# A change to a kernel

A Trainium2 kernel in raw Bass. Each change is traced through the code before it is run; then its result is given, and at the end why.

## The inputs

From the reference program:

~~~python
D_MODEL = 1024
BATCH = 1
SEQ = 256
DEPTH = 2
CTX_LEN = 256
GRID_W = 64
RMS_EPS = 1e-6
L2_EPS = 1e-6
ROPE_THETA = 10000.0
Q_BLOCK = 128
HEAD_DIM = 64
ATTN_SCALE = HEAD_DIM ** -0.5
DIFF_HEADS = 4
DIFF_V_DIM = 2 * HEAD_DIM
GQA_Q_HEADS = 8
GQA_KV_HEADS = 2
GQA_REP = GQA_Q_HEADS // GQA_KV_HEADS
DIFF_QK_W = DIFF_HEADS * 2 * HEAD_DIM
DIFF_V_W = DIFF_HEADS * DIFF_V_DIM
GQA_Q_W = GQA_Q_HEADS * HEAD_DIM
GQA_KV_W = GQA_KV_HEADS * HEAD_DIM
ATTN_SPLIT_IDX = (DIFF_QK_W, 2 * DIFF_QK_W, 2 * DIFF_QK_W + DIFF_V_W,
                  2 * DIFF_QK_W + DIFF_V_W + GQA_Q_W,
                  2 * DIFF_QK_W + DIFF_V_W + GQA_Q_W + GQA_KV_W)
ATTN_IN_W = 2 * DIFF_QK_W + DIFF_V_W + GQA_Q_W + 2 * GQA_KV_W
ATTN_OUT_W = DIFF_V_W + GQA_Q_W
GDN_HEADS = 8
GDN_HEAD_DIM = 128
GDN_W = GDN_HEADS * GDN_HEAD_DIM
GDN_CONV_K = 4
GDN_CONV_LEFT = 2
GDN_CHUNK = 64
GDN_IN_W = 4 * GDN_W + 4 * GDN_HEADS
FFN_HIDDEN = -(-8 * D_MODEL // (3 * 256)) * 256
~~~

The reference program's inputs, by name, type and shape:

~~~text
x: float32 [1, 256, 1024]
c: float32 [1, 1024]
ctx: float32 [1, 256, 1024]
c_ctx: float32 [1024]
ada_w: float32 [2, 1024, 6144]
ada_b: float32 [2, 6144]
norm_g: float32 [2, 4, 1024]
attn_w_in: float32 [1, 1024, 2304]
attn_w_out: float32 [1, 1024, 1024]
diff_lambda: float32 [1, 4, 64]
diff_subln_g: float32 [1, 128]
gqa_qk_g: float32 [1, 2, 64]
gdn_w_in: float32 [1, 1024, 4128]
gdn_conv_w: float32 [1, 4, 3072]
gdn_a_log: float32 [1, 2, 8]
gdn_dt_bias: float32 [1, 2, 8]
gdn_norm_g: float32 [1, 128]
gdn_w_out: float32 [1, 1024, 1024]
ffn_w_gate_up: float32 [2, 1024, 5632]
ffn_w_down: float32 [2, 2816, 1024]
~~~

## The kernel

This version passes the check below. Parts that the changes do not touch are left out, as marked.

~~~python
from contextlib import ExitStack
import numpy as np
import concourse.bass as bass
from concourse import mybir
F32 = mybir.dt.float32
F32R = mybir.dt.float32r
BF16 = mybir.dt.bfloat16
ALU = mybir.AluOpType
ACT = mybir.ActivationFunctionType
AXIS_X = mybir.AxisListType.X
P = 128
D = 1024
KT = D // P
CTX, LAT = 256, 256
# ... lines 15 to 20 left out
DIFF_HEADS = 4
GQA_HEADS = 8
# ... lines 23 to 28 left out
GH = 8
# ... lines 30 to 41 left out
def shape_tables():
# ... lines 43 to 55 left out
    ang = np.where((d < HEAD // 2)[:, None], rows[None, :], cols[None, :]) * freq[d % 16][:, None]
# ... lines 57 to 83 left out
QKV_STEPS = ([("gk", 0), ("gv", 0)] + [("dk", t) for t in range(4)] + [("dv", t) for t in range(4)]
             + [("dq", t) for t in range(4)] + [("gq", t) for t in range(4)])
ATT_UNITS = [(head, qb) for head in range(DIFF_HEADS + GQA_HEADS) for qb in range(T // P)]
QK_TILES = [s for s in QKV_STEPS if s[0] not in ("gv", "dv")]
V_TILES = [s for s in QKV_STEPS if s[0] in ("gv", "dv")]
NORMED = [u for u, s in enumerate(QK_TILES) if s[0] in ("gk", "gq")]
GDN_STEPS = ([("ab", 0)] + [("k", h) for h in range(GH)] + [("v", h) for h in range(GH)]
             + [("q", h) for h in range(GH)] + [("z", h) for h in range(GH)])
CONV_TILES = [s for s in GDN_STEPS if s[0] in "kvq"]
# ... lines 93 to 95 left out
def stat_at(n):
    return [u for u in NORMED if QKV_STEPS.index(QK_TILES[u]) == n - 1]
def rotate_at(n):
    return [u for u, s in enumerate(QK_TILES) if QKV_STEPS.index(s) == n - (2 if u in NORMED else 1)]
def maps_of(head):
    if head < DIFF_HEADS:
        return [(head, 0, 1 + head), (head, 1, 1 + head)]
    g, r = divmod(head - DIFF_HEADS, GQA_HEADS // GQA_KV)
    return [(DIFF_HEADS + r, g, 0)]
def map_no(n, m):
    pairs = min(n, DIFF_HEADS * 4)
    return n + pairs + m
def keys_of(qb):
    return T if qb >= CTX // P else CTX
def scan_chunk(d, step):
    return step if d == 0 else (1, 0, 3, 2)[step]
# ... lines 112 to 125 stand in the diff
    before = [n // ADA_ROUNDS - 1] if n % ADA_ROUNDS == 0 and n and n - 1 not in flush else []
    return before, [n // ADA_ROUNDS] if n in flush else []
def stream():
    out = [("ada", n) for n in ada_after("start", 0)]
    for n, (kind, t) in enumerate(QKV_STEPS):
        out += [("qkv", kind, t)] + [("ada", a) for a in ada_after("qkv", n)]
    for n in range(len(ATT_UNITS)):
        out += [("ada", a) for a in ada_after("att", n)]
    out += [("attout", m) for m in range(KT)]
    for layer in range(2):
        if layer:
            out += [("gdn", kind, t) for kind, t in GDN_STEPS] + [("gdnout", m) for m in range(KT)]
        for n in range(2 * FT):
            out += [("gate", layer, n)] + [("ada", a) for a in ada_after(f"gate{layer}", n)]
        for m in range(KT):
            out += [("down", layer, m, part) for part in range(3)]
            out += [("ada", a) for a in ada_after(f"down{layer}", m)]
    return out
def backbone(nc, x, c, ctx, c_ctx, ada_w, ada_b, norm_g, attn_w_in, attn_w_out, diff_lambda,
             diff_subln_g, gqa_qk_g, gdn_w_in, gdn_conv_w, gdn_a_log, gdn_dt_bias, gdn_norm_g,
             gdn_w_out, ffn_w_gate_up, ffn_w_down, tables, levels, out):
    with ExitStack() as stack:
# ... lines 148 to 157 left out
        N_RAW, N_SPLIT = 8, 3
# ... lines 159 to 164 left out
        w_raw = [place(f"w_raw{n}", [KT, P]) for n in range(N_RAW)]
        w_lo = [at(f"w_lo{n}", [KT, P], F32R, W_BASE + n * KT * P * 4) for n in range(N_RAW)]
# ... lines 167 to 258 left out
        raw_in = [sem(f"raw_in{n}") for n in range(N_RAW)]
# ... lines 260 to 278 left out
        gate_decay = sem("gate_decay")
        norm_sq, normed = sem("norm_sq"), sem("normed")
        tri_gates, diffs_ready = sem("tri_gates"), sem("diffs_ready")
        attn_raw, attn_ready, u_ready, vb_ready = sem("attn_raw"), sem("attn_ready"), sem("u_ready"), sem("vb_ready")
        z_ready = sem("z_ready")
        read_sq, read32 = sem("read_sq"), sem("read32")
        out_stored = sem("out_stored")
        chunks = stream()
        if LAST_SUB < 2:
            chunks = [k for k in chunks if k[0] == "ada" or k[0] in ("qkv", "attout") or k[1] == 0]
# ... lines 289 to 294 stand in the diff
            landed.append((landed[n - N_RAW] if n >= N_RAW else 0) + 16 * (2 if key[:2] == ("qkv", "gq") else 1))
        def raw_slot(key):
            return w_raw[where[key] % N_RAW]
        def wait_raw(eng, key):
            eng.wait_ge(raw_in[where[key] % N_RAW], landed[where[key]])
        def wait_product(eng, job):
            eng.wait_ge(products_done, done_at[job])
        def wait_evacuated(eng, job):
            bank, turn = turn_of[job]
            eng.wait_ge(evacuated[bank], turn)
# ... lines 305 to 308 left out
        def chunk_shape(key):
            if key[0] == "down":
                a, b = DOWN_PARTS[key[3]]
                return b - a, P
            return KT, 2 * 2 * GH if key[:2] == ("gdn", "ab") else P
# ... lines 314 to 350 left out
        LAT_CHUNK = CTX // CHUNK
# ... lines 352 to 354 left out
        def conv_step(n):
            return CONV_TILES.index(GDN_STEPS[n]) if 0 <= n < len(GDN_STEPS) and GDN_STEPS[n] in CONV_TILES else None
# ... lines 357 to 373 left out
        def core_steps(p):
            build, scan = [], []
            if p < HEAD_PAIRS:
                ahead = 2
                for c in range(CHUNKS + ahead):
                    build += [("R", p, c)] * (c < CHUNKS) + [("G", p, c - ahead)] * (c >= ahead)
# ... lines 380 to 382 left out
            if p:
                for step in range(CHUNKS):
                    scan += [(job, p - 1, step) for job, there in
                             (("KS", step > 0), ("VN", True), ("O", step >= LAT_CHUNK), ("S", step < CHUNKS - 1))
# ... lines 387 to 406 left out
        def gdn_tensor(pe, take, finish, project, to_tokens):
            def step(n):
                kind, h = GDN_STEPS[n]
                key = ("gdn", kind, h)
                project(key, key, CTX if kind in "qz" else 0, 2 if n == 0 else None, chunk_shape(key)[1])
                if n == 1:
                    wait_evacuated(pe, ("gdn", "ab", 0))
# ... lines 414 to 423 left out
            for n in range(len(GDN_STEPS) + 1):
                if n < len(GDN_STEPS):
                    step(n)
                u = conv_step(n - CONV_LAG)
                if u is not None and CONV_TILES[u][0] == "v":
# ... lines 429 to 524 left out
                read_head(h)
        def gdn_scalar(act, link, split_to, rstd, preload_logs):
            def square(e):
                tile, width = norm_tile(e)
                if e >= 2:
                    act.wait_ge(normed, e - 1)
                act.wait_ge(conv_silu, len(CONV_TILES))
                nc.scalar.activation(gdn_sq[:, e % 2, 0:width], tile, ACT.Square).then_inc(norm_sq, 1)
            act.wait_ge(pads_ready, 1)
            for n in range(len(GDN_STEPS) + 1):
# ... lines 535 to 541 stand in the diff
                        job = ("ab_turned", 0)
                        act.wait_ge(gate_pre, 1)
                        b = bank(job)[:, 0:16 * GH].rearrange("p (c n) -> p c n", c=CHUNKS)[:, :, 2 * GH:4 * GH]
                        release(nc.scalar.activation(beta_g, b, ACT.Sigmoid), job)
                        link(nc.scalar.activation(gates[:, 2], gates[:, 2], ACT.Exp))
                        nc.scalar.activation(alog_row, alog_row, ACT.Exp)
                        nc.scalar.activation(gates[:, 2], gates[:, 2], ACT.Ln, bias=one).then_inc(gate_exp, 1)
                    elif kind == "z":
                        release(nc.scalar.activation(z_fm[:, h, :], bank(key)[:, CTX:T], ACT.Copy), key)
                    else:
# ... lines 552 to 559 left out
                if u is not None:
# ... lines 561 to 591 left out
            for p in range(HEAD_PAIRS + 1):
# ... lines 593 to 595 left out
                for job in core_steps(p):
# ... lines 597 to 599 left out
                    elif kind == "R":
                        act.wait_ge(diffs_ready, p * CHUNKS + c + 1)
                        rows = units(bank(job))
                        for unit in range(4):
                            last = nc.scalar.activation(t_mat[c][:, unit, :], rows[:, unit, :], ACT.Relu,
                                                        bias=gate_cols(neg_cum, c, unit, p))
                        link(last)
# ... lines 607 to 612 left out
                        for d in range(2):
                            last = nc.scalar.activation(el[:, p % 2, c, 2 * d:2 * d + 2],
                                                        rows[:, 2 * d:2 * d + 2, end_col(d)], ACT.Exp)
                        release(last, job)
                    elif kind in ("Z", "TT"):
                        wait_product(act, job)
                        if job[2] > 1:
                            wait_product(act, ("W", p, job[2] - 1, c))
                        release(nc.scalar.activation((z_mat if kind == "Z" else t_mat)[c], units(bank(job)), ACT.Copy),
                                job)
                    elif kind == "VN":
                        wait_product(act, job)
                        nc.scalar.activation(v_new, units(bank(job)), ACT.Copy)
                        cc = [scan_chunk(unit // 2, c) for unit in range(4)]
                        for unit in range(4):
                            last = nc.scalar.activation(v_end[:, unit, :], bank(job)[:, unit * P:(unit + 1) * P],
# ... lines 629 to 635 stand in the diff
            def read_head(h):
                wait_evacuated(dve, ("osum", h))
                if h == 0:
                    dve.wait_ge(z_ready, 1)
                if h >= 2:
                    dve.wait_ge(o_lo_ready, KT + h - 1)
                link(nc.vector.scalar_tensor_tensor(out=read_t[:, h % 2, :], in0=o_fm[:, h, :],
                                                    scalar=colsA[:, R_GDN:R_GDN + 1], in1=read_squares[:, h % 2, :],
                                                    op0=ALU.mult, op1=ALU.mult))
                nc.vector.tensor_tensor(read_t[:, h % 2, :], read_t[:, h % 2, :], z_fm[:, h, :],
                                        ALU.mult).then_inc(read32, 1)
                dve.wait_ge(read32, h + 1)
# ... lines 648 to 654 stand in the diff
                    wait_product(dve, ("vt", h))
                    release(nc.vector.tensor_copy(v_tok[:, :, h, :], units(bank(("vt", h)))), ("vt", h))
                u = conv_step(n)
                if n == 0:
                    job = ("ab_turned", 0)
                    wait_product(dve, job)
                    rows = lambda ap: ap.unsqueeze(1).to_broadcast([P, CHUNKS, 2 * GH])
                    link(nc.vector.tensor_tensor(gates[:, 0], bank(job)[:, 0:16 * GH].rearrange(
                        "p (c n) -> p c n", c=CHUNKS)[:, :, 0:2 * GH], rows(dt_row), ALU.add))
                    nc.vector.tensor_scalar(gates[:, 1], gates[:, 0], 0.0, None, ALU.max)
# ... lines 665 to 681 left out
                if u is not None:
                    kind, h = CONV_TILES[u]
                    wait_evacuated(dve, ("gdn", kind, h))
# ... lines 685 to 709 left out
            for job in [job for p in range(HEAD_PAIRS + 1) for job in core_steps(p)]:
# ... lines 711 to 717 left out
                if kind == "R":
                    for unit in range(4):
                        last = nc.vector.tensor_scalar(u_of(p, c)[:, unit, :], units(bank(job))[:, unit, :],
                                                       gate_cols(cum_g, c, unit, p), 0.0, ALU.subtract, ALU.min)
                    last.then_inc(diffs_ready, 1)
                elif kind == "G":
# ... lines 724 to 727 left out
                    if c >= LAT_CHUNK:
                        for d in range(2):
                            pair = slice(2 * d, 2 * d + 2)
                            last = nc.vector.tensor_tensor(attn_of(p, c - LAT_CHUNK, pair), g[:, 2:4, :],
                                                           u_of(p, c)[:, pair, :], ALU.mult)
                        last.then_inc(attn_raw, 1)
                    for unit in range(4):
                        last = nc.vector.scalar_tensor_tensor(
                            out=n_mat[c][:, unit, :], in0=g[:, unit % 2, :], scalar=gate_cols(beta_g, c, unit, p),
                            in1=t_mat[c][:, unit, :], op0=ALU.mult, op1=ALU.mult)
                    release(last, job)
# ... lines 739 to 745 left out
                elif kind == "KS":
                    dve.wait_ge(vb_ready, p * CHUNKS + c + 1)
                    cc = [scan_chunk(unit // 2, c) for unit in range(4)]
                    for unit in range(4):
                        last = nc.vector.scalar_tensor_tensor(
# ... lines 751 to 753 left out
                    release(last, job)
                elif kind == "S" and c == 0:
                    release(nc.vector.tensor_copy(state, units(bank(job))), job)
                elif kind == "S":
                    cc = [scan_chunk(unit // 2, c) for unit in range(4)]
                    for unit in range(4):
                        last = nc.vector.scalar_tensor_tensor(
                            out=state[:, unit, :], in0=state[:, unit, :], scalar=el[:, p % 2, cc[unit], unit:unit + 1],
                            in1=bank(job)[:, unit * P:(unit + 1) * P], op0=ALU.mult, op1=ALU.add)
                    release(last, job)
                else:
                    if c > LAT_CHUNK:
                        wait_evacuated(dve, ("O", p, c - 1))
                    for d in range(2):
                        at_ = (scan_chunk(d, c) - LAT_CHUNK) * CHUNK
                        dst = o_fm[:, 2 * p:2 * p + 2, at_:at_ + CHUNK]
                        src = units(bank(job))[:, 2 * d:2 * d + 2, :]
                        if c == LAT_CHUNK:
                            last = nc.vector.tensor_copy(dst, src)
# ... lines 773 to 779 stand in the diff
            pool.wait_ge(x_updated, 2 * KT)
            for n in range(2):
                nc.gpsimd.memset(conv_in[n][:, :, 0:2], 0.0)
                last = nc.gpsimd.memset(conv_in[n][:, :, CTX + 2:CTX + 3], 0.0)
            last.then_inc(pads_ready, 1)
            def split_head(h):
                pool.wait_ge(o_hi_ready, KT + h + 1)
                split_o(h, read_t[:, h % 2, :], CTX)
            def scale_values(p, s):
                for unit in range(4):
                    last = nc.gpsimd.tensor_scalar(v_beta[:, s % 2, unit, :],
# ... lines 791 to 793 left out
                last.then_inc(vb_ready, 1)
            for p in range(HEAD_PAIRS + 1):
                for c in range(CHUNKS if p < HEAD_PAIRS else 0):
                    if p:
                        wait_product(pool, ("Z", p - 1, LEVELS - 1, c))
                    elif c == 0:
                        wait_product(pool, ("gdn", "z", GH - 1))
                    for unit in range(4):
                        last = nc.gpsimd.tensor_scalar(n_mat[c][:, unit, :], tri[unit // 2],
                                                       gate_cols(log_decay, c, unit, p), one, ALU.mult, ALU.mult)
                    last.then_inc(tri_gates, 1)
# ... lines 805 to 807 left out
                for kind, q, *rest in core_steps(p):
                    c = rest[-1] if rest else None
                    if kind == "G" and c >= LAT_CHUNK:
# ... lines 811 to 819 left out
                        for d in range(2):
                            part = attn_of(p, c - LAT_CHUNK, slice(2 * d, 2 * d + 2))
                            last = nc.gpsimd.tensor_tensor(part, part, tri[d].unsqueeze(1).to_broadcast([P, 2, P]),
                                                           ALU.mult)
                        last.then_inc(attn_ready, 1)
# ... lines 825 to 836 left out
        def _(pe):
# ... lines 838 to 857 left out
            def ada(ids):
                for n in ids:
# ... lines 860 to 865 left out
                    wait_raw(pe, ("ada", n))
                    w = raw_slot(("ada", n)).rearrange("p (t a) m -> p t (a m)", t=ADA_TILES)
# ... lines 868 to 872 left out
                    finish(m, ("ada", n))
                    for group in after:
                        turn_rows(group)
            def three(dst, stationary, moving, kk, first, last, before=None):
                for k in kk:
                    if before:
                        before(k)
                    for a, b in ((0, 0), (0, 1), (1, 0)):
                        m = nc.tensor.matmul(dst, stationary(a, k), moving(b, k),
                                             start=(first and k == kk[0] and a == b == 0),
                                             stop=(last and k == kk[-1] and a == 1))
                return m
            def weights(key):
                n = split_no[key]
                pe.wait_ge(w_hi_ready, n + 1)
                pe.wait_ge(w_lo_ready, n + 1)
                slot = (w_hi[n % N_SPLIT], w_lo[where[key] % N_RAW])
                return lambda part, k: slot[part][:, k, :]
            def h_waits(i):
                return None if i is None else (lambda k: pe.wait_ge(h_ready, i * KT + k + 1))
# ... lines 893 to 920 left out
            def out_project(i, name, base):
                for m in range(KT):
                    if m == 0:
                        pe.wait_ge(o_hi_ready, base)
                        pe.wait_ge(o_lo_ready, base)
                    project((name, m), ("y", i, m), first_out(i))
            def ffn(layer):
                i = 2 * layer + 1
                lo = first_token(i)
                for n in range(2 * FT):
                    project(("gate", layer, n), ("gate", layer, n), lo, i if n == 0 else None)
                    ada(ada_after(f"gate{layer}", n))
                for m in range(KT):
                    dst = take(("y", i, m))[:, lo:T]
                    for part, (a, b) in enumerate(DOWN_PARTS):
                        w = weights(("down", layer, m, part))
# ... lines 937 to 939 left out
                        last = three(dst, lambda p, k: w(p, k - a),
                                     lambda p, k: (act_hi, act_lo)[p][:, k, lo:T], range(a, b),
                                     part == 0, part == 2, before=hidden_there if m == 0 else None)
                        finish(last, ("down", layer, m, part))
                    done_at[("y", i, m)] = jobs[0]
                    ada(ada_after(f"down{layer}", m))
# ... lines 946 to 957 left out
            ada(ada_after("start", 0)[:ADA_FIRST])
            pre_norm(0)
            ada(ada_after("start", 0)[ADA_FIRST:])
            for n in range(len(QKV_STEPS) + 2):
                if n < len(QKV_STEPS):
                    key = ("qkv",) + QKV_STEPS[n]
                    project(key, key, 0, 0 if n == 0 else None)
                    ada(ada_after("qkv", n))
                if 0 < n <= len(QKV_STEPS) and QKV_STEPS[n - 1] in V_TILES:
                    step = QKV_STEPS[n - 1]
                    wait_evacuated(pe, ("qkv",) + step)
                    to_tokens(("v_turned",) + step, v_fm[:, V_TILES.index(step) % 2, :])
                for u in stat_at(n):
                    wait_evacuated(pe, ("qkv",) + QK_TILES[u])
                    finish(nc.tensor.matmul(take(("qk_stat", u), "side"), block_ones, qk_sq[:, u % 2, :],
                                            start=True, stop=True), ("qk_stat", u))
                for u in rotate_at(n):
                    if u in NORMED:
                        pe.wait_ge(qk_normed, NORMED.index(u) + 1)
                    else:
                        wait_evacuated(pe, ("qkv",) + QK_TILES[u])
# ... lines 979 to 981 left out
            def scores(n):
                head, qb = ATT_UNITS[n]
# ... lines 984 to 989 left out
            def turn(n):
                qb = ATT_UNITS[n][1]
# ... lines 992 to 997 left out
            def values(n):
                head, qb = ATT_UNITS[n]
# ... lines 1000 to 1012 left out
            for n in range(len(ATT_UNITS) + 4):
                if n < len(ATT_UNITS):
                    scores(n)
                    ada(ada_after("att", n))
                if 2 <= n < len(ATT_UNITS) + 2:
                    turn(n - 2)
                if 3 <= n < len(ATT_UNITS) + 3:
# ... lines 1020 to 1025 left out
            out_project(0, "attout", KT)
# ... lines 1027 to 1030 left out
            if LAST_SUB == 3:
                pre_norm(2)
                gdn_tensor(pe, take, finish, project, to_tokens)
                out_project(2, "gdnout", 2 * KT)
# ... lines 1035 to 1042 left out
                        pe.wait_ge(x_updated, LAST_SUB * KT + 4 * half + k + 1)
                        m = nc.tensor.transpose(dst[:, k * P:(k + 1) * P],
                                                xT[:, 4 * half + k, CTX + t * P:CTX + (t + 1) * P], ident)
                    finish(m, ("out", t, half))
        @block.scalar
        def _(act):
            chain = [0]
            splits = [0]
            def link(ins):
                chain[0] += 1
# ... lines 1053 to 1059 stand in the diff
                        wait_product(act, split_job(split_chunks[m - N_SPLIT]))
                    wait_raw(act, key)
                    tiles, w = chunk_shape(key)
                    nc.scalar.activation(w_hi[m % N_SPLIT][:, 0:tiles, 0:w], raw_slot(key)[:, 0:tiles, 0:w],
                                         ACT.Copy).then_inc(w_hi_ready, 1)
                    splits[0] += 1
            def preload_logs():
                nc.scalar.preload_act_table_set("natural_log_exp_and_others")
            def rstd(dst, src, job, scale):
                wait_product(act, job)
                link(nc.scalar.activation(dst, src, ACT.Ln, bias=eps, scale=scale))
                release(nc.scalar.activation(dst, dst, ACT.Exp, scale=-0.5), job)
            def pre_norm(i):
# ... lines 1073 to 1079 stand in the diff
                        wait_product(act, ("pre_sq", i, k - 4))
# ... lines 1081 to 1087 stand in the diff
                    for s in range(lo // CTX, 2):
                        a, b = STREAMS[s]
                        last = nc.scalar.activation(h_work[:, k, a:b], h_work[:, k, a:b],
                                                    ACT.Identity, scale=mod_col(layer, part + 1, k, s),
                                                    bias=mod_col(layer, part, k, s))
                    last.then_inc(h32_ready, 1)
            def take_y(i, m):
                lo = first_out(i)
                wait_product(act, ("y", i, m))
                if m >= 2:
                    act.wait_ge(y_acc_ready, i * KT + m - 1)
                nc.scalar.activation(post_views[i][1][:, m % 2, lo:T], bank(("y", i, m))[:, lo:T], ACT.Square)
                release(nc.scalar.activation(y_views[i][:, m, lo:T], bank(("y", i, m))[:, lo:T], ACT.Copy),
                        ("y", i, m))
            def post_norm(i):
                lo = first_out(i)
# ... lines 1104 to 1110 stand in the diff
                lo = first_token(i)
# ... lines 1112 to 1118 stand in the diff
                            wait_evacuated(act, ("gate", layer, n - 3))
                        release(nc.scalar.activation(s_tmp[:, j % 2, lo:T], bank(key)[:, lo:T], ACT.Silu), key)
                    else:
                        wait_evacuated(act, key)
                        nc.scalar.activation(act_hi[:, n // 2, lo:T], a_tmp[:, j % 2, lo:T],
# ... lines 1124 to 1130 stand in the diff
                (rowsA[R_C:R_C + 8, :], c_ctx.rearrange("(k p) -> k p", p=P)),
                (rowsA[R_C + 8:R_C + 16, :], c.rearrange("b (k p) -> (b k) p", p=P)),
                (rowsA[R_SUB:R_SUB + 1, :], diff_subln_g),
                (rowsA[R_GDN:R_GDN + 1, :], gdn_norm_g),
                (rowsA[R_QKG:R_QKG + 2, 0:HEAD], gqa_qk_g[0]),
                (rowsA[R_QKG:R_QKG + 2, HEAD:P], gqa_qk_g[0]),
                (rowsB[0:2 * 6 * KT, :], ada_b.rearrange("l (k p) -> (l k) p", p=P)),
                (rowsC[0:4 * 3 * GH, :], gdn_conv_w[0].rearrange("j (k p) -> (j k) p", p=P)),
                (lam_row, diff_lambda[0].rearrange("a d -> (a d)").partition_broadcast(P)),
                (dt_row, gdn_dt_bias[0].rearrange("a d -> (a d)").partition_broadcast(P)),
                (alog_row, gdn_a_log[0].rearrange("a d -> (a d)").partition_broadcast(P)),
            ]
            assert len(row_dmas) == ROW_DMAS
            for dst, src in row_dmas:
                act.dma_start(dst, src).then_inc(rows_in, 16)
            wait_evacuated(act, ("cols", 0))
            nc.scalar.activation(silu_c, colsA[:, R_C:R_C + 2 * KT].rearrange("p (s k) -> p k s", s=2),
                                 ACT.Silu).then_inc(silu_ready, 1)
# ... lines 1149 to 1160 stand in the diff
                        if u >= 3:
                            act.wait_ge(qk_out, u - 2)
                        if u in NORMED:
                            if u - 2 in NORMED:
                                act.wait_ge(qk_normed, NORMED.index(u - 2) + 1)
                            nc.scalar.activation(qk_sq[:, u % 2, :], bank(key), ACT.Square)
                        release(nc.scalar.activation(qk_n[:, u % 3, :], bank(key), ACT.Copy), key)
                    else:
                        v = V_TILES.index(QKV_STEPS[n])
                        wait_product(act, key)
                        if v >= 2:
                            wait_product(act, ("v_turned",) + V_TILES[v - 2])
                        release(nc.scalar.activation(v_fm[:, v % 2, :], bank(key), ACT.Copy), key)
# ... lines 1174 to 1181 stand in the diff
                        act.wait_ge(max_ready, map_no(n, m) + 1)
                        if n >= 3:
                            wait_product(act, ("t", n - 3))
                        release(nc.scalar.activation(probs[:, n % 3, m, 0:keys_of(qb)],
                                                     bank(("s", n, m))[:, 0:keys_of(qb)], ACT.Exp,
                                                     bias=stats[:, n % 4, m:m + 1],
                                                     accum_out=stats[:, n % 4, 2 + m:3 + m]), ("s", n, m))
                if 3 <= n < len(ATT_UNITS) + 3 and ATT_UNITS[n - 3][1] == 3:
                    head = ATT_UNITS[n - 3][0]
                    src = bank(("o", head))
# ... lines 1192 to 1204 left out
                if 2 <= n < len(ATT_UNITS) + 2:
                    keys = keys_of(ATT_UNITS[n - 2][1])
# ... lines 1207 to 1214 left out
            out_project(0, "attout")
# ... lines 1216 to 1219 left out
            if LAST_SUB == 3:
                pre_norm(2)
                gdn_scalar(act, link, split_to, rstd, preload_logs)
                out_project(2, "gdnout")
                post_norm(2)
                pre_norm(3)
                ffn(1)
                post_norm(3)
        @block.vector
        def _(dve):
            chain = [0]
            splits = [0]
            def link(ins):
                chain[0] += 1
# ... lines 1234 to 1240 stand in the diff
                    dve.wait_ge(w_hi_ready, m + 1)
                    nc.vector.tensor_tensor(w_lo[where[key] % N_RAW][:, 0:tiles, 0:w], raw_slot(key)[:, 0:tiles, 0:w],
                                            w_hi[m % N_SPLIT][:, 0:tiles, 0:w].bitcast(F32),
                                            ALU.subtract).then_inc(w_lo_ready, 1)
                    splits[0] += 1
            def take_mods(group):
                layer, g = divmod(group, ADA_GROUPS)
                part, half = divmod(g, 2)
                job, tiles = ("mod", group), ADA_WIDTH // P
                wait_product(dve, job)
# ... lines 1251 to 1262 left out
            def ada(ids):
                for n in ids:
                    before, after = ada_turns(n)
                    for group in before:
                        take_mods(group)
                    if n % ADA_ROUNDS == ADA_ROUNDS - 1:
                        wait_product(dve, ("ada", n))
                        if n >= ADA_ROUNDS:
                            wait_product(dve, ("mod", n // ADA_ROUNDS - 1))
                        nc.vector.tensor_copy(ada_rows, banks[0]).then_inc(rows_ready, 1)
                    for group in after:
                        take_mods(group)
# ... lines 1275 to 1281 stand in the diff
                    dve.wait_ge(h32_ready, i * KT + k + 1)
                    link(nc.vector.tensor_copy(h_hi[:, k, lo:T], h_work[:, k, lo:T]))
                    nc.vector.tensor_tensor(h_lo[:, k, lo:T], h_work[:, k, lo:T],
                                            h_hi[:, k, lo:T].bitcast(F32), ALU.subtract).then_inc(h_ready, 1)
            def sum_y(i, m):
                lo = first_out(i)
                acc, sq = post_views[i][2][:, lo:T], post_views[i][1][:, m % 2, lo:T]
                wait_evacuated(dve, ("y", i, m))
                if m == 0:
                    nc.vector.tensor_copy(acc, sq).then_inc(y_acc_ready, 1)
# ... lines 1292 to 1294 left out
            def post_norm(i):
                layer, part = i // 2, 3 * (i % 2) + 2
                dve.wait_ge(mods_ready, layer * 4 + (4 if i % 2 else 2))
                for k in range(KT):
                    if k + 1 in SCALED_BY_VECTOR["post"]:
                        scale_post(dve, i, k + 1, True)
                    wait_scaled(dve, "post", i, k)
                    for s in range(first_out(i) // CTX, 2):
                        a, b = STREAMS[s]
                        last = nc.vector.scalar_tensor_tensor(
                            out=xT[:, k, a:b], in0=y_views[i][:, k, a:b],
                            scalar=mod_col(layer, part, k, s), in1=xT[:, k, a:b], op0=ALU.mult, op1=ALU.add)
                    last.then_inc(x_updated, 1)
            def ffn(layer):
# ... lines 1309 to 1315 stand in the diff
                        wait_product(dve, key)
                        wait_evacuated(dve, ("gate", layer, n - 1))
                        if n >= 5:
                            dve.wait_ge(act_lo_ready, j - 1)
                        release(nc.vector.tensor_tensor(a_tmp[:, j % 2, lo:T], bank(key)[:, lo:T],
# ... lines 1321 to 1327 stand in the diff
            for n, (cols, count) in enumerate(((colsA, R_N), (ada_bias, 2 * 6 * KT), (conv_cols, 4 * 3 * GH))):
                wait_product(dve, ("cols", n))
                release(nc.vector.tensor_copy(cols[:, 0:count], bank(("cols", n))[:, 0:count]), ("cols", n))
            lam_pairs = lam_row.rearrange("p (a b d) -> p a b d", a=2, b=2)
            link(nc.vector.tensor_tensor(lam_pairs[:, :, 0, :], lam_pairs[:, :, 0, :], lam_pairs[:, :, 1, :],
                                         ALU.mult))
            nc.vector.tensor_reduce(lam_two[:, 0:2], lam_pairs[:, :, 0, :], AXIS_X, ALU.add).then_inc(lam_sums, 1)
            dve.wait_ge(lam_exps, 1)
            link(nc.vector.tensor_tensor(lam_two[:, 4:5], lam_two[:, 3:4], lam_two[:, 2:3], ALU.subtract))
            nc.vector.tensor_scalar(lam_two[:, 4:5], lam_two[:, 4:5], -LAM_INIT, None, ALU.add)
            nc.vector.tensor_scalar(sub_gain, colsA[:, R_SUB:R_SUB + 1], 1.0 - LAM_INIT, None,
                                    ALU.mult).then_inc(lam_ready, 1)
            for k in range(KT):
# ... lines 1341 to 1346 stand in the diff
                    dve.wait_ge(levels_in, 16)
                    nc.vector.tensor_copy(level_mask.rearrange("p a b c -> p (a b c)"),
# ... lines 1349 to 1355 stand in the diff
                    job = ("v_turned", kind, t)
                    wait_product(dve, job)
                    src = units(bank(job))
                    if kind == "dv":
                        release(nc.vector.tensor_copy(v_sb[:, :, t * P:(t + 1) * P], src), job)
                    else:
                        dst = v_sb[:, :, 512:768].rearrange("p t (g r d) -> p t g r d", g=GQA_KV, r=2)
                        src = src.rearrange("p t (g d) -> p t g d", g=GQA_KV)
                        nc.vector.tensor_copy(dst[:, :, :, 0, :], src)
                        release(nc.vector.tensor_copy(dst[:, :, :, 1, :], src), job)
# ... lines 1366 to 1381 left out
            def maxima(n):
                head, qb = ATT_UNITS[n]
# ... lines 1384 to 1387 left out
            def normalize(n):
                head, qb = ATT_UNITS[n]
# ... lines 1390 to 1400 left out
                    dve.wait_ge(lam_ready, 1)
                link(nc.vector.tensor_tensor(stats[:, n % 4, 5:6], stats[:, n % 4, 5:6], lam_two[:, 4:5], ALU.mult))
                nc.vector.scalar_tensor_tensor(out=p[:, 0, :], in0=p[:, 1, :], scalar=stats[:, n % 4, 5:6],
                                               in1=p[:, 0, :], op0=ALU.mult, op1=ALU.add).then_inc(probs_ready, 1)
            def split_o(tile):
                nc.vector.tensor_copy(h_hi[:, tile, :], o_sb[:, tile, :]).then_inc(o_hi_ready, 1)
            for n in range(len(ATT_UNITS) + 4):
                if n < len(ATT_UNITS):
                    maxima(n)
# ... lines 1410 to 1417 stand in the diff
                        wait_evacuated(dve, ("o", head - 1))
                        wait_evacuated(dve, ("o", head))
                        split_o(DIFF_HEADS + (head - DIFF_HEADS) // 2)
                if n in SUBLN_AT:
                    h = SUBLN_AT.index(n)
                    wait_evacuated(dve, ("o_stat", h))
                    nc.vector.scalar_tensor_tensor(out=o_sb[:, h, :], in0=o_sb[:, h, :], scalar=sub_gain,
                                                   in1=o_sq, op0=ALU.mult, op1=ALU.mult).then_inc(o_scaled, 1)
# ... lines 1426 to 1432 stand in the diff
            ffn(0)
            post_norm(1)
            if LAST_SUB == 3:
# ... lines 1436 to 1442 stand in the diff
                ffn(1)
                post_norm(3)
            for half in range(2):
                for t in range(LAT // P):
                    job = ("out", t, half)
                    wait_product(dve, job)
                    release(nc.vector.tensor_copy(out_sb[:, t, half * 512:(half + 1) * 512], bank(job)), job)
        @block.gpsimd
        def _(pool):
# ... lines 1452 to 1475 left out
            for n in range(len(QKV_STEPS) + 2):
                for u in rotate_at(n):
                    if u in NORMED:
                        pool.wait_ge(qk_normed, NORMED.index(u) + 1)
                    else:
                        wait_evacuated(pool, ("qkv",) + QK_TILES[u])
# ... lines 1482 to 1486 left out
                    if u < 5:
                        last = nc.gpsimd.tensor_copy(k_sb[:, u, :], qk_n[:, u % 3, :])
                    else:
                        for half in range(2):
                            last = nc.gpsimd.tensor_scalar(q_sb[:, u - 5, half, :], qk_n[:, u % 3, :],
                                                           tab[:, C_HALF + half:C_HALF + half + 1], one,
                                                           ALU.mult, ALU.mult)
                    last.then_inc(qk_out, 1)
# ... lines 1495 to 1509 left out
        def _(sp):
            def columns(w, lo, width=P):
                return w[:, lo:lo + width].rearrange("(k p) m -> p k m", p=P)
            def source(key):
                kind = key[0]
                if kind == "ada":
# ... lines 1516 to 1519 left out
                if kind == "qkv":
                    col = {"gk": GK_COL, "gv": GV_COL, "dk": DK_COL, "dv": DV_COL, "dq": DQ_COL}
                    return columns(attn_w_in[0], col[key[1]] + key[2] * P)
                if kind == "attout":
                    return columns(attn_w_out[0], key[1] * P)
                if kind == "gate":
                    j, up = divmod(key[2], 2)
                    return columns(ffn_w_gate_up[key[1]], up * FFN + j * P)
                if kind == "down":
                    a, b = DOWN_PARTS[key[3]]
                    return columns(ffn_w_down[key[1]][a * P:b * P, :], key[2] * P)
                if kind == "gdn":
# ... lines 1532 to 1538 left out
            for n, key in enumerate(chunks):
                if key == ("qkv",) + QKV_STEPS[1]:
                    sp.dma_start(level_f32, levels).then_inc(levels_in, 16)
                if n >= N_RAW:
                    last = chunks[n - N_RAW]
                    wait_product(sp, split_job(last))
                slot, done = w_raw[n % N_RAW], raw_in[n % N_RAW]
                if key[:2] == ("qkv", "gq"):
# ... lines 1547 to 1549 left out
                                     columns(attn_w_in[0], col, HEAD)).then_inc(done, 16)
                else:
                    src = source(key)
                    dst = slot.rearrange("p (t a) m -> p t (a m)", t=ADA_TILES) if key[0] == "ada" else slot
                    sp.dma_start(dst[:, 0:src.shape[1], 0:src.shape[2]], src).then_inc(done, 16)
            for t in range(LAT // P):
                for half in range(2):
                    wait_evacuated(sp, ("out", t, half))
                sp.dma_start(out[0, t * P:(t + 1) * P, :], out_sb[:, t, :]).then_inc(out_stored, 16)
            sp.wait_ge(out_stored, 16 * (LAT // P))
# ... lines 1560 to 1565 stand in the diff
        return key
    return ("y", 0 if key[0] == "attout" else 2, key[1])
_INS = ['x', 'c', 'ctx', 'c_ctx', 'ada_w', 'ada_b', 'norm_g', 'attn_w_in', 'attn_w_out', 'diff_lambda',
        'diff_subln_g', 'gqa_qk_g', 'gdn_w_in', 'gdn_conv_w', 'gdn_a_log', 'gdn_dt_bias', 'gdn_norm_g',
        'gdn_w_out', 'ffn_w_gate_up', 'ffn_w_down']
def kernel(**inputs):
    import numpy as _np
    import concourse.bacc as _bacc
    from concourse import mybir as _mybir
    from concourse.bass_utils import run_bass_kernel_spmd as _run
# ... lines 1576 to 1585 left out
~~~

## The check

Each version is built for the chip and then run in the instruction-level simulator with its race detector on. The run must end, and the outputs must be finite and agree with the reference within bounds. A version can fail by a data race, a semaphore race, a deadlock, NaN or inf, wrong values, a read of memory that it has not written, or a refusal by the build. The simulator fills memory that was never written with NaN and refuses most reads of bytes that still belong to an earlier tile. The race detector takes semaphore waits and drains, with what follows from them, as order. Queue order serves between TensorE's matmuls and transposes, except in the row-tile case below; on another engine it does not order a compute instruction's write after an earlier compute instruction's read, whatever the distance. It also counts as data races, when nothing orders them, two engines on one PSUM bank and 32-partition quadrant, reads included; two matmuls from different row tiles of one tiling mode into one bank and quadrant; and two Pool instructions in which different Q7 cores both read or both write the same 16 partitions, the cores being counted from each operand's start partition. A wait on an engine's compute instruction covers its earlier compute instructions. Most reads of SBUF or PSUM bytes last written under another tensor's name are refused, padding included.

## Change 1, to the kernel above

~~~diff
--- before.py
+++ after.py
@@ -112,14 +112,15 @@
 def ada_after(phase, step):
     if phase == "start":
         return list(range(16))
-    if phase == "qkv":
-        return [16 + step]
-    if phase == "att" and step % 3 == 2 and step // 3 < 14:
-        return [34 + step // 3]
-    if phase == "gate0":
-        return [48 + step]
-    if phase == "down0" and 0 <= step < 4:
-        return [92 + step]
+    pair = lambda base, m: [base + 2 * m, base + 2 * m + 1]
+    if phase == "qkv" and step % 2:
+        return pair(16, step // 2)
+    if phase == "att" and step % 6 == 5 and step // 6 < 7:
+        return pair(34, step // 6)
+    if phase == "gate0" and step % 2:
+        return pair(48, step // 2)
+    if phase == "down0" and step in (1, 3):
+        return pair(92, step // 2)
     return []
 def ada_turns(n):
     flush = (ada_after("start", 0)[-1], ADA_N - 1)
@@ -289,6 +290,9 @@
         where = {key: n for n, key in enumerate(chunks)}
         split_chunks = [key for key in chunks if key[0] != "ada"]
         split_no = {key: n for n, key in enumerate(split_chunks)}
+        def ahead(key, stop=None):
+            last = len(split_chunks) - 1 if stop is None else split_no[stop]
+            return min(split_no[key] + 2, last)
         FIRST_CHUNK = [("qkv", "gk", 0), ("gate", 0, 0), ("gdn", "ab", 0), ("gate", 1, 0)]
         landed = []
         for n, key in enumerate(chunks):
@@ -535,7 +539,7 @@
                 if n < len(GDN_STEPS):
                     kind, h = GDN_STEPS[n]
                     key = ("gdn", kind, h)
-                    split_to(min(where[key] + 2, where[("gdn", "z", GH - 1)]))
+                    split_to(ahead(key, ("gdn", "z", GH - 1)))
                     wait_product(act, key)
                     if kind == "ab":
                         release(nc.scalar.activation(conv_out[1][0:4 * GH, :], bank(key)[0:4 * GH, :], ACT.Copy), key)
@@ -629,7 +633,7 @@
                                                         ACT.Copy, scale=wl[:, q % 2, cc[unit], unit:unit + 1])
                         release(last, job)
             head_squares(readout_heads(HEAD_PAIRS).stop)
-            split_to(where[("gdnout", 0)] + 2)
+            split_to(ahead(("gdnout", 0)))
             for h in readout_heads(HEAD_PAIRS + 1):
                 read_head(h)
         def gdn_vector(dve, link, split_to):
@@ -648,7 +652,7 @@
                 nc.vector.tensor_copy(h_hi[:, h, CTX:T], read_t[:, h % 2, :]).then_inc(o_hi_ready, 1)
             for n in range(len(GDN_STEPS) + 1):
                 if n < len(GDN_STEPS):
-                    split_to(min(where[("gdn",) + GDN_STEPS[n]] + 2, where[("gdn", "z", GH - 1)]))
+                    split_to(ahead(("gdn",) + GDN_STEPS[n], ("gdn", "z", GH - 1)))
                 u = conv_step(n - CONV_LAG)
                 if u is not None and CONV_TILES[u][0] == "v":
                     h = CONV_TILES[u][1]
@@ -773,7 +777,7 @@
                         else:
                             last = nc.vector.tensor_tensor(dst, dst, src, ALU.add)
                     release(last, job)
-            split_to(where[("gdnout", 0)] + 2)
+            split_to(ahead(("gdnout", 0)))
             for h in readout_heads(HEAD_PAIRS + 1):
                 read_head(h)
         def gdn_gpsimd(pool, link, split_o):
@@ -1053,7 +1057,7 @@
                 ins.then_inc(act_chain, 1)
                 act.wait_ge(act_chain, chain[0])
             def split_to(n):
-                while splits[0] < len(split_chunks) and where[split_chunks[splits[0]]] <= n:
+                while splits[0] <= n:
                     m = splits[0]
                     key = split_chunks[m]
                     if m >= N_SPLIT:
@@ -1073,7 +1077,7 @@
                 lo = first_token(i)
                 layer, part = i // 2, 3 * (i % 2)
                 if i:
-                    split_to(where[FIRST_CHUNK[i]] + 2)
+                    split_to(ahead(FIRST_CHUNK[i]))
                 for k in range(KT):
                     x_ready(act, i, k)
                     if k >= 4:
@@ -1081,7 +1085,7 @@
                     nc.scalar.activation(pre_sq[:, k % 4, lo:T], xT[:, k, lo:T],
                                          ACT.Square).then_inc(pre_sq_ready, 1)
                 rstd(pre_rstd[:, lo:T], bank(("pre", i))[:, lo:T], ("pre", i), 1.0 / D)
-                split_to(where[FIRST_CHUNK[i]] + 2)
+                split_to(ahead(FIRST_CHUNK[i]))
                 act.wait_ge(mods_ready, layer * 4 + (3 if part else 1))
                 for k in range(KT):
                     wait_scaled(act, "pre", i, k)
@@ -1104,7 +1108,7 @@
                 rstd(post_views[i][0][:, lo:T], bank(("post", i))[:, lo:T], ("post", i), 1.0 / D)
             def out_project(i, name):
                 for m in range(KT):
-                    split_to(where[(name, m)] + 2)
+                    split_to(ahead((name, m)))
                     take_y(i, m)
             def ffn(layer):
                 i = 2 * layer + 1
@@ -1112,7 +1116,7 @@
                 for n in range(2 * FT):
                     key = ("gate", layer, n)
                     j = layer * FT + n // 2
-                    split_to(where[key] + 2)
+                    split_to(ahead(key))
                     if n % 2 == 0:
                         wait_product(act, key)
                         if n >= 4:
@@ -1124,7 +1128,7 @@
                                              ACT.Copy).then_inc(act_hi_ready, 1)
                 preload_logs()
                 for m in range(KT):
-                    split_to(where[("down", layer, m, 2)] + 2)
+                    split_to(ahead(("down", layer, m, 2)))
                     take_y(i, m)
             row_dmas = [
                 (rowsA[R_NORM:R_NORM + 64, :], norm_g.rearrange("l n (k p) -> (l n k) p", p=P)),
@@ -1149,12 +1153,11 @@
             preload_logs()
             act.wait_ge(lam_sums, 1)
             nc.scalar.activation(lam_two[:, 2:4], lam_two[:, 0:2], ACT.Exp).then_inc(lam_exps, 1)
-            split_to(N_RAW - 1)
             pre_norm(0)
             for n in range(len(QKV_STEPS) + 2):
                 if n < len(QKV_STEPS):
                     key = ("qkv",) + QKV_STEPS[n]
-                    split_to(where[key] + 2)
+                    split_to(ahead(key))
                     if QKV_STEPS[n] in QK_TILES:
                         u = QK_TILES.index(QKV_STEPS[n])
                         wait_product(act, key)
@@ -1174,8 +1177,8 @@
                 for u in stat_at(n):
                     rstd(qk_sq[:, u % 2, :], bank(("qk_stat", u)), ("qk_stat", u), 1.0 / HEAD)
             for n in range(len(ATT_UNITS) + 4):
-                for a in ada_after("att", n):
-                    split_to(where[("ada", a)] + 2)
+                if n == SPLIT_OUT_AT:
+                    split_to(ahead(("attout", 0)))
                 if n < len(ATT_UNITS):
                     head, qb = ATT_UNITS[n]
                     for m in range(len(maps_of(head))):
@@ -1234,7 +1237,7 @@
                 ins.then_inc(dve_chain, 1)
                 dve.wait_ge(dve_chain, chain[0])
             def split_to(n):
-                while splits[0] < len(split_chunks) and where[split_chunks[splits[0]]] <= n:
+                while splits[0] <= n:
                     m = splits[0]
                     key = split_chunks[m]
                     tiles, w = chunk_shape(key)
@@ -1275,7 +1278,7 @@
             def pre_norm(i):
                 lo = first_token(i)
                 if i:
-                    split_to(where[FIRST_CHUNK[i]] + 2)
+                    split_to(ahead(FIRST_CHUNK[i]))
                 for k in range(KT):
                     if (k + 1) in SCALED_BY_VECTOR["pre"]:
                         scale_pre(dve, i, k + 1, True)
@@ -1309,7 +1312,7 @@
                 i = 2 * layer + 1
                 lo = first_token(i)
                 for n in range(2 * FT):
-                    split_to(where[("gate", layer, n)] + 2)
+                    split_to(ahead(("gate", layer, n)))
                     if n % 2:
                         j = layer * FT + n // 2
                         key = ("gate", layer, n)
@@ -1321,7 +1324,7 @@
                                                         s_tmp[:, j % 2, lo:T], ALU.mult), key)
                     ada(ada_after(f"gate{layer}", n))
                 for m in range(KT):
-                    split_to(where[("down", layer, m, 2)] + 2)
+                    split_to(ahead(("down", layer, m, 2)))
                     sum_y(i, m)
                     ada(ada_after(f"down{layer}", m))
             nc.vector.memset(banks[0], 0.0).then_inc(ada_cleared, 1)
@@ -1341,6 +1344,7 @@
                 wait_product(dve, ("x", k))
                 release(nc.vector.tensor_copy(xT[:, k, :], bank(("x", k))), ("x", k))
             ada(ada_after("start", 0))
+            split_to(ahead(FIRST_CHUNK[0]))
             pre_norm(0)
             for n in range(len(QKV_STEPS) + 2):
                 if n == LEVELS_STEP:
@@ -1349,7 +1353,7 @@
                                           level_f32).then_inc(levels_ready, 1)
                 if n < len(QKV_STEPS):
                     kind, t = QKV_STEPS[n]
-                    split_to(where[("qkv", kind, t)] + 2)
+                    split_to(ahead(("qkv", kind, t)))
                     ada(ada_after("qkv", n))
                 if 0 < n <= len(QKV_STEPS) and QKV_STEPS[n - 1] in V_TILES:
                     kind, t = QKV_STEPS[n - 1]
@@ -1410,8 +1414,8 @@
                     ada(ada_after("att", n))
                 if 1 <= n < len(ATT_UNITS) + 1:
                     normalize(n - 1)
-                for a in ada_after("att", n):
-                    split_to(where[("ada", a)] + 2)
+                if n == SPLIT_OUT_AT:
+                    split_to(ahead(("attout", 0)))
                 if 3 <= n < len(ATT_UNITS) + 3 and ATT_UNITS[n - 3][1] == 3:
                     head = ATT_UNITS[n - 3][0]
                     if head >= DIFF_HEADS and head % 2:
@@ -1426,7 +1430,7 @@
                     dve.wait_ge(o_scaled, h + 1)
                     split_o(h)
             for m in range(KT):
-                split_to(where[("attout", m)] + 2)
+                split_to(ahead(("attout", m)))
                 sum_y(0, m)
             post_norm(0)
             pre_norm(1)
@@ -1436,7 +1440,7 @@
                 pre_norm(2)
                 gdn_vector(dve, link, split_to)
                 for m in range(KT):
-                    split_to(where[("gdnout", m)] + 2)
+                    split_to(ahead(("gdnout", m)))
                     sum_y(2, m)
                 post_norm(2)
                 pre_norm(3)
@@ -1560,6 +1564,7 @@
 ROW_DMAS = 12
 LAST_SUB = 3
 LEVELS_STEP = 4
+SPLIT_OUT_AT = len(ATT_UNITS) - 4
 SUBLN_AT = [4 * h + 7 for h in range(DIFF_HEADS)]
 def split_job(key):
     if key[0] in ("ada", "gate", "down", "qkv", "gdn"):
~~~

### Trace

1. The hunks in diff order.
   - `ada_after`: the ada chunks come in pairs after every second step (every sixth in attention). This moves chunk positions in `stream()`, and so `where`, the `w_raw` slots and the `landed` counts.
   - `ahead(key, stop)`: new helper, returning a split number, capped by `stop` or by the last split chunk.
   - GDN scalar and vector: `split_to` takes `ahead(..., ("gdn","z",GH-1))`, and `ahead(("gdnout",0))` before the readout.
   - `split_to` on both engines: the loop becomes `while splits[0] <= n`, counted in split chunks and no longer in stream positions.
   - `pre_norm`, `out_project`, `ffn`, `down`: `ahead(...)` replaces `where[...] + 2`.
   - Scalar start: `split_to(N_RAW - 1)` is removed.
   - Vector start: `split_to(ahead(FIRST_CHUNK[0]))` is added before `pre_norm(0)`.
   - QKV loop, both engines: `split_to(ahead(key))`, with no stop.
   - Attention loop, both engines: the split per ada becomes one split at `n == SPLIT_OUT_AT`, which is 48 - 4 = 44.

2. Is every ada chunk still issued once and in order?
   - QKV has 2 + 4·4 = 18 steps. The odd ones 1..17 give 16,17 up to 32,33.
   - Attention steps 5, 11, ..., 41 give 34,35 up to 46,47.
   - FFN_HIDDEN is 2816, so FT = 22 and there are 44 gate steps. The odd ones give 48..91.
   - Down steps 1 and 3 give 92,93 and 94,95.

   The set is 0..95, ascending, as before. Every pair starts at an even number, so a round boundary (`n % ADA_ROUNDS == 0`, four per round if the left-out constant is 4) falls on the first of a pair. Scalar, Vector, PE and `stream()` all read the same function. The numbering holds.

3. Was the removed `split_to(N_RAW - 1)` doing anything? It split chunks with `where <= 7`. Positions 0..15 are the start adas, which are not in `split_chunks`. It split nothing, so no wait is lost.

4. Can the new Vector split before `pre_norm(0)` block? `ahead(("qkv","gk",0))` is 2, so Vector waits `w_hi_ready` up to 3. Scalar reaches the same split after its `rstd` in `pre_norm(0)`, which needs squares and the PE statistic but nothing from Vector's `pre_norm`.
   - Positions are q0 = 16, q1 = 17, ada 18, 19, q2 = 20.
   - The load of 20 waits for `split_job(chunks[12])`, which is ada 12.
   - PE runs that in its start list, and Vector has already finished `ada(ada_after("start", 0))`.

   Nothing there waits on the split.

5. A middle QKV trip, n = 3. `ahead` gives split 5. Scalar runs `wait_product(act, split_job(split_chunks[m - N_SPLIT]))` with m = 5, so it needs q2, then `wait_raw`. Positions run in groups of four (two q, two ada), so q5 is at 25 and its load waits for chunk 17, which is q1. q1 and q2 need splits 1 and 2, both made earlier. This trip passes.

6. The last QKV trips. Split chunks 0..17 are the QKV tiles; split 18 is `("attout", 0)`, because ada is excluded from `split_chunks`.
   - At n = 15, `ahead` is 17, still a QKV tile.
   - At n = 16, `min(split_no[key] + 2, last)` is 18, and with no `stop`, `last` is `len(split_chunks) - 1`. The QKV call passes no stop, on either engine.

   So Scalar, at the head of step 16 and before `wait_product(act, key)` for q16, must split attout 0.

7. When does the raw data of attout 0 arrive? Positions:
   - 0..15 start adas
   - 16..51 the 18 QKV tiles and 18 adas
   - 52..65 adas 34..47
   - 66 attout 0

   Its slot is 66 % 8 = 2. The slot's loads are 2, 10, 18, 26, 34, 42, 50, 58, 66, none of them a `gq` tile (those stand at 44, 45, 48, 49), so `landed[66]` is 9·16 = 144. The SP loop does `wait_product(sp, split_job(last))` with `last = chunks[58]`. Chunk 58 is ada 34 + (58 - 52) = ada 40. Until that product, `raw_in2` can reach at most 128, and Scalar's `wait_raw` wants 144.

8. When does PE produce ada 40? `pair(34, 3)` gives 40, 41 at attention step 23, through `ada(ada_after("att", n))` after `scores(23)`. Can PE get there while Scalar stands in step 16?
   - PE can project q16 and q17: split 17 was made at n = 15.
   - q16 is `("gq", 2)`, which is in NORMED. `stat_at(17)` returns its u, and PE then does `wait_evacuated(pe, ("qkv",) + QK_TILES[u])`.
   - The evacuation of q16 is `release(nc.scalar.activation(qk_n[:, u % 3, :], bank(key), ACT.Copy), key)`, which stands after the blocked split in Scalar's queue.

   PE therefore stops at QKV n = 17 and never enters the attention loop. Scalar's split waits for SP, SP for PE's ada 40, PE for Scalar's evacuation. The cycle holds no timing choice.

9. Could SP's wait be met another way, or Scalar skip the split? `wait_product` tests `products_done` against `done_at`, PE's own count, so only PE's progress meets it. `raw_in` of slot 2 is incremented only by SP's loads. The old loop stopped at n = 16 because `where[key] + 2` fell short of position 66; the new loop counts only split chunks, so the attention adas no longer hold it back. Vector joins at its own step 16, at `dve.wait_ge(w_hi_ready, m + 1)` with m = 18.

10. The later places, briefly.
   - Step 44 would find adas 34..47 issued by step 41. Its attout 2 at 68 waits for chunk 60, ada 42, at step 29, so that placement is sound.
   - Gate 0: gate n+2 stands four positions past gate n and waits for one four before it, already computed.
   - Down, m = 1: (2,1) stands four past (1,2), its load waits for (0,1), and its split waits for the product of (1,1). Sound.
   - From GDN on there is no ada in the stream, so `ahead` equals the old bound.
   - `w_lo` lies on `w_raw`; Vector still writes it after `w_hi_ready`, so the overwrite stays ordered.

11. Weighing. No new operand or shape appears, and no earlier fault was found. The wait cycle at QKV step 16 is met on every schedule, before attention begins. The forecast is that the version stops there, with Scalar, SP, PE and Vector waiting on one another.

Verdict before the run: it deadlocks (chance of passing: 3 in 100).

### Result

The version deadlocked.

~~~text
DeadlockException: Deadlock detected!
simulate(): machine quiescent with 10 timeline(s) still parked — deadlock:
  Core 0: ACT waits for SP, SP waits for PE, PE waits for ACT.
  Core 0: ACT is stuck at I-9650 (Activation, kernel.py:1067): raw_in2 (Sem111) is 128 and must be >= 144. SP I-15603 (DMACopy, kernel.py:1558) would add 16, but comes 6 instructions after I-15591, where SP is stuck; 29 more instructions would add to it.
  Core 0: SP is stuck at I-15591 (DMACopy, kernel.py:1558): products_done (Sem100) is 97 and must be >= 120. PE I-948 (Matmult, kernel.py:976) would add 1, but comes 1 instruction after I-947, where PE is stuck; 889 more instructions would add to it.
  Core 0: PE is stuck at I-947 (EventSemaphore, just before kernel.py:976): evacuated5 (Sem106) is 9 and must be >= 10. ACT I-9655 (Activation, kernel.py:1170) would add 1, but comes 3 instructions after I-9650, where ACT is stuck; 137 more instructions would add to it.
  Core 0: DVE is stuck at I-12451 (TensorTensor, kernel.py:1245): w_hi_ready (Sem117) is 18 and must be >= 19. ACT I-9650 (Activation, kernel.py:1067) would add 1, but ACT is stuck at it; 184 more instructions would add to it.
  C
~~~

## Trying a fix

Steps 6 to 8 found it: ACT at raw_in2 128 of 144, SP at products_done 97 of 120, PE at evacuated5 9 of 10. The uncapped QKV `ahead` set it off; both engines need the last QKV tile as stop. The message's end is cut.

~~~diff
--- before.py
+++ after.py
@@ -1158,5 +1158,5 @@
                 if n < len(QKV_STEPS):
                     key = ("qkv",) + QKV_STEPS[n]
-                    split_to(ahead(key))
+                    split_to(ahead(key, ("qkv",) + QKV_STEPS[-1]))
                     if QKV_STEPS[n] in QK_TILES:
                         u = QK_TILES.index(QKV_STEPS[n])
@@ -1354,5 +1354,5 @@
                 if n < len(QKV_STEPS):
                     kind, t = QKV_STEPS[n]
-                    split_to(ahead(("qkv", kind, t)))
+                    split_to(ahead(("qkv", kind, t), ("qkv",) + QKV_STEPS[-1]))
                     ada(ada_after("qkv", n))
                 if 0 < n <= len(QKV_STEPS) and QKV_STEPS[n - 1] in V_TILES:
~~~

At n = 16 and 17 the bound stays 17, so Scalar reaches the evacuation of q16 and PE enters attention. `attout` 0 to 2 are then split at step 44, after adas 40 to 42, on which their loads wait. No buffer or count is added. The remaining risk is a fault in the paired adas of the gate or down phase that the early stop hid; recounting those waits shows no cycle, so a pass is likely. Chance of passing: 88 in 100.

The patched version passed the check.

The pass confirms that capping both QKV loops ends the cycle and that no later split place deadlocks in the simulator; the patched version was not run on a chip. It cures the fault. Neither hunk was tested alone. The paired adas and the count in split chunks stay. Only the split of `attout` 0 and 1 that the uncapped bound asked for at QKV steps 16 and 17 goes; with `attout` 2 they are split at `SPLIT_OUT_AT`. "Steps 6 to 8 found it" passes over step 8's "ada 40": SP likely stops earlier, at ada 34's product.

## Why change 1 failed

The rule comes from the code: a wait that only the engines blocked behind it can satisfy never ends. Before the change, `where[key] + 2` counted the ada chunks too, so it gave 50 at QKV step 16, short of position 66. The Trainium skill's debugging page names unsatisfiable semaphore waits as a cause of hangs, so a chip would hang too (not run).

The trace in hindsight. The forecast of a deadlock was right. Step 6 decided it: `ahead` is 18 at n = 16.

Step 8 is false in "SP for PE's ada 40". Ada 40 gates the load of position 66, but SP stops six instructions before that one. That is likely the load of position 60, which waits for `chunks[52]`, ada 34, issued at attention step 5. The cycle is unchanged, since PE has not entered attention.

Step 2 is false in "Scalar, Vector, PE and `stream()` all read the same function". The diff removes the only printed Scalar read of `ada_after`.

Step 2's round of four and step 10's "`w_lo` lies on `w_raw`" rest on left-out lines; neither decides anything.

The pass of the patched version settles step 10's later split places as free of deadlock in the simulator.

To carry over. When a prefetch bound changes from stream positions to a count that skips some chunks, find the furthest chunk that each wait now reaches, above all at the last steps of a phase. Check that nothing its load waits for depends on work queued behind that wait.
